# A change to a kernel

A Trainium2 kernel in raw Bass. Each change is traced through the code before it is run; then its result is given, and at the end why.

## The inputs

From the reference program:

~~~python
D_MODEL = 1024
BATCH = 1
SEQ = 256
DEPTH = 2
D_FF = 2816
GDN_HEADS = 8
GDN_DK = 128
GDN_DV = 128
CONV_K = 4
CHUNK = 64
MLA_HEADS = 8
Q_LORA = 384
KV_LORA = 256
QK_NOPE = 128
QK_ROPE = 64
V_HEAD = 128
ROPE_THETA = 10000.0
Q_BLOCK = 128
EPS = 1e-6
N_MOD = 9
GDN_QK = GDN_HEADS * GDN_DK
GDN_V = GDN_HEADS * GDN_DV
GDN_CONV_C = 2 * GDN_QK + GDN_V
MLA_QK = QK_NOPE + QK_ROPE
IN_SIZES = (GDN_CONV_C, GDN_V, GDN_HEADS, GDN_HEADS, Q_LORA, KV_LORA, QK_ROPE, D_MODEL, D_MODEL)
N_IN = GDN_CONV_C + GDN_V + 2 * GDN_HEADS + Q_LORA + KV_LORA + QK_ROPE + 2 * D_MODEL
MEM_LEN = 256
RMS_EPS = 1e-6
NEG_INF = -1e30
FOX_HEAD_DIM = 64
FOX_HEADS = (D_MODEL // 2) // FOX_HEAD_DIM
DIFF_QK_DIM = 64
DIFF_V_DIM = 2 * DIFF_QK_DIM
DIFF_HEADS = (D_MODEL // 2) // DIFF_V_DIM
ATTN_IN_WIDTH = 3 * FOX_HEADS * FOX_HEAD_DIM + FOX_HEADS + DIFF_HEADS * (4 * DIFF_QK_DIM + DIFF_V_DIM)
MLSTM_HEADS = 4
MLSTM_V_DIM = D_MODEL // MLSTM_HEADS
MLSTM_QK_DIM = MLSTM_V_DIM // 2
def setup_inputs(seed=0):
    out = dict(first_inputs(seed))
    for name, value in second_inputs(seed + 1).items():
        if name != "x":
            out[name + "_2"] = value
    return out
def setup_inputs(seed=0):
    import zlib
    import numpy as np
    out = dict(_drawn_inputs(seed))
    spreads = {}
    factors = {'mla_q_lat_gain': 7.07,
     'mla_kv_lat_gain': 3.098,
     'mla_q_norm': 7.186,
     'mla_k_norm': 7.267,
     'mix_norm_2': 4.035,
     'xattn_norm_2': 8.0,
     'mem_norm_2': 8.0,
     'ffn_norm_2': 4.45,
     'diff_lq2_2': 4.779,
     'diff_lk2_2': 8.0,
     'diff_subln_2': 7.915,
     'mlstm_b_i_2': 8.0,
     'mlstm_head_norm_2': 8.0,
     'ffn_conv_b_2': 4.237,
     'final_norm_2': 2.812}
    for name, (base, spread) in spreads.items():
        noise = np.random.default_rng([zlib.crc32(name.encode()), seed]).standard_normal(out[name].shape)
        drawn = base * np.exp(spread * noise) if base else spread * noise
        out[name] = __import__('jax').numpy.asarray(drawn.astype(out[name].dtype))
    for name, factor in factors.items():
        out[name] = (out[name] * factor).astype(out[name].dtype)
    return out
~~~

## The kernel

This version passes the check below. Parts that the changes do not touch are left out, as marked.

~~~python
from contextlib import ExitStack
import math
import numpy as np
import concourse.bass as bass
from concourse import mybir
F32 = mybir.dt.float32
I32 = mybir.dt.int32
ALU = mybir.AluOpType
ACT = mybir.ActivationFunctionType
AXX = mybir.AxisListType.X
P = 128
T = 256
D = 1024
KD = D // P
DEPTH = 2
DFF = 2816
NF = DFF // P
EPS = 1e-6
RING = 7
TPS = 16
NEG = -1e30
GH = 8
MH = 8
FH = 8
# ... lines 25 to 30 stand in the diff
SLABS_2 = 2 * (9 + 4 + 4 + 16 + 33)
SLABS = DEPTH * SLABS_1 + SLABS_2
# ... lines 33 to 40 left out
def columns(table):
    at, out = 0, {}
# ... lines 43 to 45 left out
    return out, at
C1, N1 = columns(_C1)
C2, N2 = columns(_C2)
# ... lines 49 to 55 stand in the diff
        self.before = {n: 0 for n in PER_LAYER}
        self.local = {n: 0 for n in PER_LAYER}
    def enter(self, layer):
# ... lines 59 to 61 left out
        self.layer = layer
# ... lines 63 to 69 left out
        self.layer = None
    def value(self, name, more=0):
        v = self.before[name] + self.local[name] + more
        return v if self.layer is None else self.layer * PER_LAYER[name] + v
    def next(self, name, n=1):
        self.local[name] += n
        return self.value(name)
def build(nc, wstream, xT, memT, pos, par1, par2, pars, const, outT):
    ctx = ExitStack()
    with ctx:
# ... lines 80 to 86 left out
        sq = sb("sq", [P, KD, T])
# ... lines 88 to 92 left out
        mods = sb("mods", [P, 72])
        mulc = sb("mulc", [P, 48])
# ... lines 95 to 100 left out
        small = sb("small", [P, 256])
# ... lines 102 to 105 left out
        psum = ctx.enter_context(nc.psum_tensor("psum", [P, 8, 512], F32))
# ... lines 107 to 109 left out
        ones, ident, upper, rot = K("ones"), K("ident"), K("upper"), K("rot")
        level = [kst[:, CK["levels"][0] + P * s:CK["levels"][0] + P * (s + 1)] for s in range(7)]
        half = [kst[:, CK["half"][0] + P * s:CK["half"][0] + P * (s + 1)] for s in range(2)]
        def C(name, j=0):
            a = C1[name][0] + j
            return p1c[:, a:a + 1]
        def L2(layer, name, j=0):
            a = C2[name][0] + j
            return p2[:, layer, a:a + 1]
        def S(name, j=0):
            a = CS[name][0] + j
            return psm[:, a:a + 1]
        def area(at, *shape):
            n = int(np.prod(shape))
            v = arena[:, at:at + n]
            if len(shape) == 1:
                return v
            names = "abcd"[:len(shape)]
            kw = {m: s for m, s in zip(names, shape)}
            return v.rearrange(f"p ({' '.join(names)}) -> p {' '.join(names)}", **kw)
# ... lines 130 to 132 left out
        qkv = area(0, 24, T)
        zg = area(6144, 8, T)
        gates = area(8192, 16, T)
        lat = area(12288, 6, T)
        ba = area(13824, 2, T)
        TMP = 14336
        MT = area(TMP, 8, P)
# ... lines 140 to 146 stand in the diff
        vn = area(TMP + 8192, 8, P)
        RB = area(TMP + 9216, 4, P)
        ktok = area(TMP + 9728, 4, P)
        SB = area(TMP + 10240, 4, P)
# ... lines 151 to 159 left out
        LB = area(TMP + 6144, 2, 2, 2, T)
# ... lines 161 to 178 left out
        slab_used = sem("slab_used")
        bank_free = sem("bank_free")
        products_for_dve = sem("products_for_dve")
        products_for_act = sem("products_for_act")
        operands_of_dve = sem("operands_of_dve")
        inputs_for_act = sem("inputs_for_act")
        operands_of_act = sem("operands_of_act")
        functions_for_dve = sem("functions_for_dve")
# ... lines 187 to 194 left out
        def col(at, b, n=1):
# ... lines 196 to 230 left out
        def _(sp):
# ... lines 232 to 258 left out
        def _(pe):
            cnt = Count()
            at = [0, 0]
            def slab_wait(i, more=0):
                turn = 16 * (i // RING + 1 + (0 if cnt.layer is not None else at[1]))
                v = turn if cnt.layer is None else cnt.layer * (16 * TURNS_1) + turn
                pe.wait_ge(landed[i % RING], v + more)
            def tile_at(slot, t, n=P):
                return ring[:, slot, t * P:t * P + n]
            def fresh():
                pe.wait_ge(bank_free, cnt.value("bank_free"))
            def linear(nt, kt, rhs, event=None, tps=TPS, burst=False):
                fresh()
                left = nt * kt
                t = 0
                job = 0
                for n in range(nt):
                    if n % 2 == 0:
                        if job >= 3 and not burst:
                            pe.wait_ge(bank_free, cnt.value("bank_free", job - 2))
                        job += 1
                    out = psum[:, (job - 1) % 4, (n % 2) * T:(n % 2 + 1) * T]
                    for k in range(kt):
                        if event and n == 0:
                            pe.wait_ge(sems[event], cnt.next(event))
                        if t == 0:
                            slab_wait(at[0])
                        mm = pe.matmul(out, lhsT=tile_at(at[0] % RING, t), rhs=rhs(k), start=k == 0,
                                       stop=k == kt - 1)
                        t += 1
                        left -= 1
                        if t == tps or left == 0:
                            mm.then_inc(slab_used, 1)
                            at[0] += 1
                            t = 0
                cnt.local["bank_free"] += job
# ... lines 295 to 336 left out
            def tokens_out(nslab, lhs):
                fresh()
                for j in range(nslab):
                    slab_wait(at[0])
                    if j >= 3:
                        pe.wait_ge(bank_free, cnt.value("bank_free", j - 2))
                    for t in range(2):
                        for k in range(KD):
                            mm = pe.matmul(psum[:, j % 4, t * T:(t + 1) * T],
                                           lhsT=lhs(k)[:, t * P:(t + 1) * P],
                                           rhs=ring[:, at[0] % RING, k * T:(k + 1) * T], start=k == 0,
                                           stop=k == KD - 1)
# ... lines 349 to 357 stand in the diff
                for b in range(n512):
                    mm = pe.matmul(psum[:, b], lhsT=ones, rhs=src[:, 2 * b:2 * b + 2].rearrange("p a t -> p (a t)"),
                                   start=True, stop=True)
                mm.then_inc(products_for_act, 1)
            def attention(kind):
                units = heads_plan(kind)
                n = len(units)
                for i in range(n + 2):
# ... lines 366 to 383 left out
                    if 0 <= i - 2 < n:
# ... lines 385 to 395 left out
                        if u["out"]:
                            mm.then_inc(products_for_dve, 1)
                pe.wait_ge(operands_of_dve, cnt.next("operands_of_dve"))
            def rows(src, nh, width):
                for i in range(nh):
                    a = i * width
                    mm = pe.matmul(psum[:, a // 512, a % 512:a % 512 + width],
# ... lines 403 to 412 stand in the diff
                                      ident)
                mm.then_inc(products_for_dve, 1)
                for g in range(2):
                    pe.wait_ge(operands_of_dve, cnt.next("operands_of_dve"))
                    for j in range(4):
                        hh = 4 * g + j
                        mm = pe.matmul(psum[:, j], lhsT=ident[:, hh:hh + 1].broadcast_to((P, P)),
                                       rhs=ba[:, :, :].rearrange("p a t -> p (a t)"), start=True, stop=True)
                    mm.then_inc(products_for_dve, 1)
# ... lines 422 to 449 stand in the diff
                                pe.matmul(psum[:, 2 + u // 4, u % 4 * P:(u % 4 + 1) * P], lhsT=TTI[:, u],
                                          rhs=XB[:, u], start=True, stop=True)
# ... lines 452 to 485 stand in the diff
                norm(3)
                linear(12, 3, lambda k: lat[:, k], event="operands_of_dve", tps=12)
                norm(2)
                linear(8, 2, lambda k: lat[:, 3 + k], event="operands_of_dve", burst=True)
                fresh()
                slab_wait(at[0])
# ... lines 492 to 513 left out
                mm.then_inc(products_for_dve, 1)
# ... lines 515 to 521 stand in the diff
                tokens_out(4, lambda k: memn[:, k])
# ... lines 523 to 528 left out
            pe.wait_ge(bank_free, cnt.next("bank_free", 3))
            with pe.Fori(0, DEPTH) as layer:
# ... lines 531 to 534 left out
                at[0] = 12
# ... lines 536 to 552 stand in the diff
                cnt.leave(("bank_free", "operands_of_dve", "operands_of_act"))
            at[:] = [0, DEPTH * TURNS_1]
            norm(KD)
# ... lines 556 to 561 left out
            rows(fr[:, 0], FH, T).then_inc(products_for_dve, 1)
# ... lines 563 to 565 left out
            pe.wait_ge(operands_of_dve, cnt.next("operands_of_dve"))
# ... lines 567 to 577 stand in the diff
            pe.wait_ge(operands_of_dve, cnt.next("operands_of_dve"))
            for t in range(2):
                pe.transpose(psum[:, 5, t * P:(t + 1) * P], fr[:, 1, t * P:(t + 1) * P], ident)
            rows(fr[:, 0], LH, T).then_inc(products_for_dve, 1)
# ... lines 582 to 584 left out
            for i in range(LH):
                for a in range(2):
                    mm = pe.matmul(psum[:, i // 2, i % 2 * T:(i % 2 + 1) * T], lhsT=ones, rhs=sq[:, 2 * i + a],
                                   start=a == 0, stop=a == 1)
# ... lines 589 to 605 stand in the diff
                act.drain()
                E(std[:], std[:], ACT.Exp, scale=-0.5).then_inc(functions_for_dve, 1)
                if shift is not None:
                    for k in range(kt):
                        act.wait_ge(inputs_for_act, cnt.next("inputs_for_act"))
                        E(dst[:, k], dst[:, k], ACT.Identity, bias=shift(k)).then_inc(operands_of_act, 1)
            def roots(nb, scale, dst, squares=None):
                squares = rs8b if squares is None else squares
# ... lines 614 to 623 left out
            def in_place(dst, func, event="functions_for_dve", scale=1.0, bias=0.0):
                act.wait_ge(inputs_for_act, cnt.next("inputs_for_act"))
                E(dst, dst, func, scale=scale, bias=bias).then_inc(sems[event], 1)
# ... lines 627 to 639 left out
            def attention(kind):
                units = heads_plan(kind)
                n = len(units)
                for i in range(n + 1):
                    if i < n:
                        b = i % 2
                        act.wait_ge(inputs_for_act, cnt.next("inputs_for_act"))
                        for m in range(len(units[i]["maps"])):
                            for t in range(2):
                                src = LB[:, b, m, t]
                                if kind == "mem":
                                    src = psum[:, b * 2, t * T:(t + 1) * T]
# ... lines 652 to 680 left out
            def gelu_gates(layer):
                def one(n, s, i):
                    v = cnt.value("inputs_for_act", s + 1)
                    act.wait_ge(inputs_for_act, v if i is None else i * RING + v)
                    a = C2["cb"][0]
                    bias = p2[:, layer, a + s:a + s + 1] if i is None else p2[:, layer, bass.ds(i * RING + (a + s), 1)]
                    E(gate4[:, 0], gate4[:, 0], ACT.Gelu_apprx_tanh, bias=bias).then_inc(functions_for_dve, 1)
# ... lines 688 to 690 left out
                for s in range(NF // RING * RING, NF):
# ... lines 692 to 698 stand in the diff
                return zero8[:, k:k + 1]
            act.wait_ge(inputs_in, 96)
            act.wait_ge(fills_ready, 1)
            E(cond[:], psm[:, CS["c"][0]:CS["c"][1]], ACT.Silu).then_inc(functions_for_dve, 1)
            act.wait_ge(inputs_for_act, cnt.next("inputs_for_act"))
            E(cosT[:], cosT[:], ACT.Sin)
            E(sinT[:], sinT[:], ACT.Sin).then_inc(functions_for_dve, 1)
            with act.Fori(0, DEPTH) as layer:
                cnt.enter(layer)
                act.wait_ge(inputs_for_act, cnt.next("inputs_for_act"))
                E(C("a_neg"), C("a_neg"), ACT.Exp).then_inc(functions_for_dve, 1)
# ... lines 710 to 721 stand in the diff
                in_place(small[:, NEG_EG:NEG_EG + 16], ACT.Exp)
                for g in range(2):
                    act.wait_ge(inputs_for_act, cnt.next("inputs_for_act"))
                    E(DT, DT, ACT.Exp)
                    E(eg, sq4b[:, :, P:T], ACT.Exp).then_inc(functions_for_dve, 1)
                    for s in range(1, 7):
# ... lines 728 to 733 stand in the diff
                norm(2, None, None)
                cnt.local["slab_used"] += 5
                roots(4, 1.0 / 192, rs8b, sq4b)
# ... lines 737 to 743 stand in the diff
            softplus_tail(fr[:, 0], fr[:, 1])
            attention("fox")
            act.wait_ge(inputs_for_act, cnt.next("inputs_for_act"))
            E(col(LAM, 0, 2), col(LAM, 0, 2), ACT.Exp).then_inc(functions_for_dve, 1)
# ... lines 748 to 765 stand in the diff
            V = nc.vector
            D = dve.drain
            TS, TT, STT = V.tensor_scalar, V.tensor_tensor, V.scalar_tensor_tensor
            at = [0]
# ... lines 770 to 772 left out
            def inverse_root(r=None, m=None, rr=None):
                r = std[:] if r is None else r
                m = ms[:] if m is None else m
                dve.wait_ge(functions_for_dve, cnt.next("functions_for_dve"))
# ... lines 777 to 780 left out
                STT(out=m, in0=m, scalar=-0.5, in1=rr, op0=ALU.mult, op1=ALU.mult)
# ... lines 782 to 790 stand in the diff
                           op1=ALU.mult).then_inc(sems["inputs_for_act" if shifted else "operands_of_dve"], 1)
            def jobs(nt, kt, tps=TPS, per=2):
                for j in range((nt + per - 1) // per):
                    n = min(per, nt - per * j)
                    last = (per * j + n) * kt - 1
                    dve.wait_ge(slab_used, cnt.value("slab_used", last // tps + 1))
                    yield per * j, n, psum[:, j % 4, 0:n * T].rearrange("p (a t) -> p a t", a=n)
                cnt.local["slab_used"] += (nt * kt + tps - 1) // tps
# ... lines 799 to 805 stand in the diff
                        last = TT(x[:, n0:n0 + n], x[:, n0:n0 + n], b, ALU.add)
                    else:
                        for a in range(n):
# ... lines 809 to 814 stand in the diff
                dve.wait_ge(landed[slab % RING], v if i is None else i * 32 + v)
# ... lines 816 to 825 left out
            def swiglu(ada=False):
                step = 2 if ada else 1
                cnt.local["slab_used"] += 0
                def one(s, i):
# ... lines 830 to 838 left out
                    dst = hidden[:, s] if i is None else hidden[:, bass.ds(i * RING + s, 1)].rearrange("p a t -> p (a t)")
# ... lines 840 to 845 left out
                if ada:
                    done = NF // RING * RING
# ... lines 848 to 864 left out
            def conv_taps(dst, src, taps):
                nt = len(taps)
                first = 4 - nt
# ... lines 868 to 882 left out
            def attention(kind, scale):
                units = heads_plan(kind)
                n = len(units)
                def stage(i):
# ... lines 887 to 889 left out
                    for m in range(nm):
                        s = psum[:, b * 2 + m].rearrange("p (a t) -> p a t", a=2)
                        dst = LB[:, b, m]
# ... lines 893 to 968 left out
            def delta_rule():
                U8 = upper.unsqueeze(1).broadcast_to((P, 8, P))
                I8 = ident.unsqueeze(1).broadcast_to((P, 8, P))
                def lev(s):
# ... lines 973 to 981 stand in the diff
                TS(ba[:, 1], ba[:, 1], 0.0, None, ALU.max)
# ... lines 983 to 1003 left out
                for g in range(2):
# ... lines 1005 to 1011 left out
                    last.then_inc(inputs_for_act, 1)
                    dve.wait_ge(functions_for_dve, cnt.next("functions_for_dve"))
                    TT(DT, DT, U8, ALU.mult)
                    TT(qe, qkv[:, 4 * g:4 * g + 4, P:T], eg, ALU.mult)
# ... lines 1016 to 1043 stand in the diff
                    D()
# ... lines 1045 to 1059 stand in the diff
                        bc = BC + 8 + 4 * g + j
# ... lines 1061 to 1075 stand in the diff
            def mla():
                norm(lat[:, 0:3], 3, lambda k: C("q_lat_gain", k), lat, shifted=False)
                copy_out(12, 3, lambda a, n: area(a * T, n, T), tps=12)
                norm(lat[:, 3:5], 2, lambda k: C("kv_lat_gain", k), lat[:, 3:5], shifted=False)
                for j in range(4):
                    dve.wait_ge(slab_used, cnt.value("slab_used", 1))
                    V.tensor_copy(kn[:, 2 * j:2 * j + 2], psum[:, j].rearrange("p (a t) -> p a t", a=2)).then_inc(bank_free, 1)
# ... lines 1083 to 1124 left out
                    TT(krs[r, i], kr[r], rs8[r, i], ALU.mult)
# ... lines 1126 to 1132 stand in the diff
                for n0, n, b in jobs(8, KD):
                    V.tensor_copy(xv[:, :, n0 * P:n0 * P + T], b).then_inc(bank_free, 1)
# ... lines 1135 to 1141 stand in the diff
                    V.tensor_copy(cbuf[:, :, 3:3 + T],
                                                  psum[:, s % RING % 4].rearrange("p (a t) -> p a t", a=2)).then_inc(bank_free, 1)
# ... lines 1144 to 1152 left out
                    dst = hidden[:, s] if i is None else hidden[:, bass.ds(i * RING + s, 1)].rearrange("p a t -> p (a t)")
# ... lines 1154 to 1198 left out
            with dve.Fori(0, DEPTH) as layer:
# ... lines 1200 to 1203 left out
                for n in range(12):
                    if n >= 2:
                        dve.wait_ge(slab_used, cnt.value("slab_used", n - 1))
# ... lines 1207 to 1209 left out
                norm(x, KD, lambda k: mulc[:, k:k + 1], h)
# ... lines 1211 to 1217 stand in the diff
                        V.tensor_copy(zg[:, n0 - 24:n0 - 22], b).then_inc(bank_free, 1)
                    else:
                        V.tensor_copy(ba[:, 0], b[:, 0])
                        TS(ba[:, 1], b[:, 1], C("dt"), None, ALU.add).then_inc(bank_free, 1)
                D()
# ... lines 1223 to 1232 stand in the diff
                mla()
                for n0, n, b in jobs(8, KD):
                    v = gates[:, 8 + n0:8 + n0 + n]
                    TT(v, v, b, ALU.mult)
# ... lines 1237 to 1245 stand in the diff
            V.memset(kz, 0.0)
            V.memset(va, 0.0)
            D()
            for n0, n, b in jobs(17, KD):
                if n0 < 8:
                    V.tensor_copy(qa[:, n0:n0 + n], b).then_inc(bank_free, 1)
# ... lines 1252 to 1305 left out
            residual(KD, None)
# ... lines 1307 to 1313 stand in the diff
                    V.tensor_copy(og[:, n0 - 8:n0 - 6], b).then_inc(bank_free, 1)
                else:
                    TS(fr[:, 0], b[:, 0], S("b_i"), None, ALU.add)
                    TS(fr[:, 1], b[:, 1], S("b_f"), None, ALU.add).then_inc(bank_free, 1)
            D()
            D().then_inc(inputs_for_act, 1)
            D().then_inc(inputs_for_act, 1)
# ... lines 1321 to 1338 left out
            TT(sq[:], h[:], h[:], ALU.mult).then_inc(operands_of_dve, 1)
# ... lines 1340 to 1344 left out
                TT(h[:, k], h[:, k], og[:, k], ALU.mult).then_inc(operands_of_dve, 1)
# ... lines 1346 to 1353 stand in the diff
            D().then_inc(result_ready, 1)
# ... lines 1355 to 1361 left out
def slabs_of(*parts, tps=TPS):
    tiles = np.concatenate([p.reshape(-1, P, P) for p in parts])
# ... lines 1364 to 1381 left out
def lay_out(i):
    w = []
    par1, par2 = [], []
    for l in range(DEPTH):
# ... lines 1386 to 1391 left out
        at = np.cumsum([0, 3072, 1024, 8, 8, 384, 256, 64, 1024, 1024])
        qkv, z, b, a, ql, kl, kp, ga, gb = (win[:, at[n]:at[n + 1]] for n in range(9))
# ... lines 1394 to 1414 left out
    for l in range(DEPTH):
        if l == 0:
            win = np.asarray(i["attn_w_in_2"][0])
            at = np.cumsum([0, 512, 512, 512, 8, 512, 512, 512])
# ... lines 1419 to 1422 left out
        else:
            win = np.asarray(i["mlstm_w_in_2"][0])
            at = np.cumsum([0, 1024, 1024, 4, 4, 1024])
# ... lines 1426 to 1487 left out
~~~

## The check

Each version is built for the chip and then run in the instruction-level simulator with its race detector on. The run must end, and the outputs must be finite and agree with the reference within bounds. A version can fail by a data race, a semaphore race, a deadlock, NaN or inf, wrong values, a read of memory that it has not written, or a refusal by the build. The simulator fills memory that was never written with NaN and refuses most reads of bytes that still belong to an earlier tile.

## Change 1, to the kernel above

~~~diff
--- before.py
+++ after.py
@@ -25,6 +25,8 @@
 DH = 4
 LH = 4
 XH = 4
+FILL_NORMS = (32, 24)
+FILL_DECAY, FILL_T, FILL_X = 16, 4, 4
 XSCALE = 1.0 / 16
 LAMBDA_INIT = 0.8 - 0.6 * math.exp(0.0)
 SLABS_1 = 36 + 33 + 17 + 3 + 8 + 4 + 3 + 2 + 4 + 4 + 33
@@ -49,7 +51,7 @@
 CS, NS = columns(_CS)
 CK, NK = columns(_CK)
 PER_LAYER = dict(slab_used=SLABS_1, bank_free=106, products_for_dve=46, products_for_act=30,
-                 operands_of_dve=97, operands_of_act=44, inputs_for_act=52, functions_for_dve=82)
+                 operands_of_dve=107, operands_of_act=52, inputs_for_act=60, functions_for_dve=82)
 class Count:
     def __init__(self):
         self.layer = None
@@ -140,7 +142,7 @@
         TI = area(TMP + 1024, 8, P)
         TTI = area(TMP + 2048, 8, P)
         XB = area(TMP + 3072, 8, P)
-        EB = area(TMP + 4096, 8, P)
+        EBS = [area(TMP + 4096, 8, P), area(TMP + 9216, 8, P)]
         QK = area(TMP + 5120, 8, P)
         DT = area(TMP + 6144, 8, P)
         vtok = area(TMP + 7168, 8, P)
@@ -349,9 +351,12 @@
                     mm.then_inc(slab_used, 1)
                     at[0] += 1
                 cnt.local["bank_free"] += nslab
-            def norm(kt):
-                pe.wait_ge(operands_of_dve, cnt.next("operands_of_dve"))
+            def norm(kt, squared=False):
+                if not squared:
+                    pe.wait_ge(operands_of_dve, cnt.next("operands_of_dve"))
                 for k in range(kt):
+                    if squared and k % 2 == 0:
+                        pe.wait_ge(operands_of_act, cnt.next("operands_of_act"))
                     mm = pe.matmul(psum[:, 7, 0:T], lhsT=ones, rhs=sq[:, k], start=k == 0, stop=k == kt - 1)
                 mm.then_inc(products_for_act, 1)
             def sum_heads(n512, src):
@@ -403,10 +408,31 @@
                                    lhsT=ident[:, i:i + 1].broadcast_to((P, P)), rhs=src, start=True,
                                    stop=True)
                 return mm
+            def filler():
+                total, base, first = 22 * KD, cnt.value("bank_free"), at[0]
+                done = [0]
+                def fill(tiles):
+                    for f in range(done[0], min(done[0] + tiles, total)):
+                        job, n, k = f // TPS, f // KD % 2, f % KD
+                        if f % TPS == 0:
+                            slab_wait(first + job)
+                            if job >= 2:
+                                pe.wait_ge(bank_free, base + (job - 1))
+                        mm = pe.matmul(psum[:, 6 + job % 2, n * T:(n + 1) * T],
+                                       lhsT=tile_at((first + job) % RING, f % TPS), rhs=h[:, k], start=k == 0,
+                                       stop=k == KD - 1)
+                        if f % TPS == TPS - 1:
+                            mm.then_inc(slab_used, 1)
+                    done[0] = min(done[0] + tiles, total)
+                at[0] += 11
+                cnt.local["bank_free"] += 11
+                return fill
             def delta_rule():
-                for _ in range(2):
+                fill = filler()
+                for tiles in FILL_NORMS:
                     pe.wait_ge(operands_of_dve, cnt.next("operands_of_dve"))
                     sum_heads(4, sq)
+                    fill(tiles)
                 pe.wait_ge(operands_of_dve, cnt.next("operands_of_dve"))
                 for a in range(4):
                     mm = pe.transpose(psum[:, 5, a * P:(a + 1) * P], ba[:, a // 2, a % 2 * P:(a % 2 + 1) * P],
@@ -422,28 +448,30 @@
                     for u in range(8):
                         j, c = u // 2, u % 2
                         kk = qkv[:, 8 + 4 * g + j, c * P:(c + 1) * P]
-                        qq = qkv[:, 4 * g + j, c * P:(c + 1) * P]
-                        pe.matmul(psum[:, 4 + u // 4, u % 4 * P:(u % 4 + 1) * P], lhsT=kk, rhs=kk,
-                                  start=True, stop=True)
-                        mm = pe.matmul(psum[:, 6 + u // 4, u % 4 * P:(u % 4 + 1) * P], lhsT=kk, rhs=qq,
+                        mm = pe.matmul(psum[:, 4 + u // 4, u % 4 * P:(u % 4 + 1) * P], lhsT=kk, rhs=kk,
                                        start=True, stop=True)
                     mm.then_inc(products_for_dve, 1)
+                    fill(FILL_DECAY)
                     pe.wait_ge(operands_of_dve, cnt.next("operands_of_dve"))
                     for u in range(8):
+                        pe.transpose(psum[:, u // 4, u % 4 * P:(u % 4 + 1) * P], TTI[:, u], ident)
+                    for u in range(8):
                         j, c = u // 2, u % 2
-                        pe.transpose(psum[:, 6 + u // 4, u % 4 * P:(u % 4 + 1) * P],
-                                     qkv[:, 16 + 4 * g + j, c * P:(c + 1) * P], ident)
-                    for j in range(4):
-                        pe.transpose(psum[:, 5, j * P:(j + 1) * P], qkv[:, 8 + 4 * g + j, 0:P], ident)
-                    for u in range(8):
-                        mm = pe.transpose(psum[:, u // 4, u % 4 * P:(u % 4 + 1) * P], TTI[:, u], ident)
+                        pe.matmul(psum[:, 2 + u // 4, u % 4 * P:(u % 4 + 1) * P],
+                                  lhsT=qkv[:, 8 + 4 * g + j, c * P:(c + 1) * P],
+                                  rhs=qkv[:, 4 * g + j, c * P:(c + 1) * P], start=True, stop=True)
+                        mm = pe.transpose(psum[:, 4 + u // 4, u % 4 * P:(u % 4 + 1) * P],
+                                          qkv[:, 16 + 4 * g + j, c * P:(c + 1) * P], ident)
                     mm.then_inc(products_for_dve, 1)
+                    fill(FILL_T)
                     for s in range(1, 7):
                         pe.wait_ge(operands_of_dve, cnt.next("operands_of_dve"))
                         for u in range(8):
-                            mm = pe.matmul(psum[:, u // 4, u % 4 * P:(u % 4 + 1) * P], lhsT=EB[:, u],
+                            mm = pe.matmul(psum[:, u // 4, u % 4 * P:(u % 4 + 1) * P], lhsT=EBS[s % 2][:, u],
                                            rhs=TI[:, u], start=True, stop=True)
                         mm.then_inc(products_for_act, 1)
+                        fill(FILL_X)
+                        pe.wait_ge(operands_of_dve, cnt.next("operands_of_dve"))
                         pe.wait_ge(operands_of_act, cnt.next("operands_of_act"))
                         for u in range(8):
                             if s < 6:
@@ -452,34 +480,38 @@
                             mm = pe.matmul(psum[:, 4 + u // 4, u % 4 * P:(u % 4 + 1) * P], lhsT=XB[:, u],
                                            rhs=TTI[:, u], start=True, stop=True)
                         mm.then_inc(products_for_dve, 1)
+                        fill(FILL_T)
                     pe.wait_ge(operands_of_dve, cnt.next("operands_of_dve"))
                     for j in range(4):
-                        mm = pe.matmul(psum[:, 0, j * P:(j + 1) * P], lhsT=TTI[:, 2 * j], rhs=RB[:, j],
+                        pe.matmul(psum[:, 0, j * P:(j + 1) * P], lhsT=TTI[:, 2 * j], rhs=RB[:, j],
+                                  start=True, stop=True)
+                    for j in range(4):
+                        mm = pe.transpose(psum[:, 1, j * P:(j + 1) * P], qkv[:, 8 + 4 * g + j, 0:P], ident)
+                    mm.then_inc(products_for_dve, 1)
+                    pe.wait_ge(operands_of_dve, cnt.next("operands_of_dve"))
+                    for j in range(4):
+                        mm = pe.matmul(psum[:, 2, j * P:(j + 1) * P], lhsT=ktok[:, j], rhs=RB[:, j],
                                        start=True, stop=True)
                     mm.then_inc(products_for_dve, 1)
                     pe.wait_ge(operands_of_dve, cnt.next("operands_of_dve"))
                     for j in range(4):
-                        mm = pe.matmul(psum[:, 1, j * P:(j + 1) * P], lhsT=ktok[:, j], rhs=RB[:, j],
-                                       start=True, stop=True)
-                    mm.then_inc(products_for_dve, 1)
-                    pe.wait_ge(operands_of_dve, cnt.next("operands_of_dve"))
-                    for j in range(4):
-                        mm = pe.matmul(psum[:, 2, j * P:(j + 1) * P], lhsT=qkv[:, 8 + 4 * g + j, P:T],
+                        mm = pe.matmul(psum[:, 3, j * P:(j + 1) * P], lhsT=qkv[:, 8 + 4 * g + j, P:T],
                                        rhs=SB[:, j], start=True, stop=True)
                     mm.then_inc(products_for_dve, 1)
                     pe.wait_ge(operands_of_dve, cnt.next("operands_of_dve"))
                     for j in range(4):
-                        mm = pe.matmul(psum[:, 3, j * P:(j + 1) * P], lhsT=TTI[:, 2 * j + 1], rhs=RB[:, j],
+                        mm = pe.matmul(psum[:, 0, j * P:(j + 1) * P], lhsT=TTI[:, 2 * j + 1], rhs=RB[:, j],
                                        start=True, stop=True)
                     mm.then_inc(products_for_dve, 1)
                     pe.wait_ge(operands_of_dve, cnt.next("operands_of_dve"))
                     for u in range(8):
                         j, c = u // 2, u % 2
-                        out = psum[:, 6 + u // 4, u % 4 * P:(u % 4 + 1) * P]
+                        out = psum[:, 4 + u // 4, u % 4 * P:(u % 4 + 1) * P]
                         mm = pe.matmul(out, lhsT=vn[:, u], rhs=QK[:, u], start=True, stop=c == 0)
                         if c == 1:
                             mm = pe.matmul(out, lhsT=SB[:, j], rhs=qe[:, j], start=False, stop=True)
                     mm.then_inc(products_for_dve, 1)
+                fill(22 * KD)
                 pe.wait_ge(operands_of_dve, cnt.next("operands_of_dve"))
                 sum_heads(4, sq)
             def mla():
@@ -515,7 +547,7 @@
                 pe.wait_ge(operands_of_dve, cnt.next("operands_of_dve"))
                 attention("mla")
             def cross(layer):
-                norm(KD)
+                norm(KD, True)
                 linear(8, KD, lambda k: h[:, k], event="operands_of_act")
                 norm(KD)
                 linear(8, KD, lambda k: memn[:, k], event="operands_of_act")
@@ -536,17 +568,15 @@
                 norm(KD)
                 pairs(lambda k: h[:, k], "operands_of_act", ada=True)
                 linear(8, NF, lambda k: hidden[:, k])
-                norm(KD)
+                norm(KD, True)
                 linear(34, KD, lambda k: h[:, k], event="operands_of_act")
-                linear(6, KD, lambda k: h[:, k])
-                linear(16, KD, lambda k: h[:, k])
                 fresh()
                 delta_rule()
                 linear(8, KD, lambda k: h[:, k], event="operands_of_dve")
                 mla()
                 linear(8, KD, lambda k: h[:, k])
                 linear(8, KD, lambda k: gates[:, 8 + k])
-                norm(KD)
+                norm(KD, True)
                 pairs(lambda k: h[:, k], "operands_of_act")
                 linear(8, NF, lambda k: hidden[:, k])
                 assert at[0] == SLABS_1, at[0]
@@ -567,11 +597,11 @@
             sum_heads(2, sq)
             linear(8, KD, lambda k: h[:, k], event="operands_of_dve")
             cross(0)
-            norm(KD)
+            norm(KD, True)
             pairs(lambda k: h[:, k], "operands_of_act")
             pe.wait_ge(operands_of_dve, cnt.next("operands_of_dve"))
             linear(8, NF, lambda k: hidden[:, k])
-            norm(KD)
+            norm(KD, True)
             linear(18, KD, lambda k: h[:, k], event="operands_of_act")
             tokens_out(4, lambda k: h[:, k])
             fresh()
@@ -589,17 +619,21 @@
             mm.then_inc(products_for_act, 1)
             linear(8, KD, lambda k: h[:, k], event="operands_of_dve")
             cross(1)
-            norm(KD)
+            norm(KD, True)
             pairs(lambda k: h[:, k], "operands_of_act")
             pe.wait_ge(operands_of_dve, cnt.next("operands_of_dve"))
             linear(8, NF, lambda k: hidden[:, k])
-            norm(KD)
+            norm(KD, True)
             assert at[0] == SLABS_2, at[0]
         @block.scalar
         def _(act):
             cnt = Count()
             E = nc.scalar.activation
-            def norm(kt, shift, dst):
+            def norm(kt, shift, dst, squared=False):
+                if squared:
+                    for k in range(0, kt, 2):
+                        act.wait_ge(inputs_for_act, cnt.next("inputs_for_act"))
+                        E(sq[:, k:k + 2], x[:, k:k + 2], ACT.Square).then_inc(operands_of_act, 1)
                 act.wait_ge(products_for_act, cnt.next("products_for_act"))
                 E(std[:], psum[:, 7, 0:T], ACT.Ln, bias=epsc[:, 0:1], scale=1.0 / (kt * P))
                 E(ms[:], psum[:, 7, 0:T], ACT.Identity, bias=epsc[:, 0:1], scale=1.0 / (kt * P))
@@ -692,7 +726,7 @@
                     one(s, s, None)
                 cnt.local["inputs_for_act"] += NF
             def cross(layer):
-                norm(KD, zeros, h)
+                norm(KD, zeros, h, True)
                 norm(KD, zeros, memn)
                 attention("mem")
             def zeros(k):
@@ -710,12 +744,11 @@
                 cnt.local["slab_used"] += 12
                 norm(KD, lambda k: mods[:, k:k + 1], h)
                 swiglu_gate(ada=True)
-                norm(KD, lambda k: mods[:, 24 + k:25 + k], h)
+                norm(KD, lambda k: mods[:, 24 + k:25 + k], h, True)
                 conv_silu(12)
                 softplus_tail(ba[:, 1], std[:])
                 in_place(ba[:, 0], ACT.Sigmoid)
                 in_place(zg, ACT.Silu)
-                in_place(gates, ACT.Sigmoid)
                 cnt.local["slab_used"] += 17 + 3 + 8
                 roots(4, 1.0, sq4b)
                 roots(4, 1.0, sq4b)
@@ -728,6 +761,7 @@
                         act.wait_ge(products_for_act, cnt.next("products_for_act"))
                         E(XB.rearrange("p (b a) t -> p b (a t)", a=4), psum[:, 0:2, :], ACT.Identity
                           ).then_inc(operands_of_act, 1)
+                in_place(gates, ACT.Sigmoid)
                 roots(4, 1.0 / P, sq4b)
                 cnt.local["slab_used"] += 4
                 norm(3, None, None)
@@ -737,7 +771,7 @@
                 roots(4, 1.0 / 192, rs8b, sq4b)
                 attention("mla")
                 cnt.local["slab_used"] += 8
-                norm(KD, lambda k: mods[:, 48 + k:49 + k], h)
+                norm(KD, lambda k: mods[:, 48 + k:49 + k], h, True)
                 swiglu_gate()
                 cnt.leave(("slab_used", "products_for_act", "inputs_for_act"))
             norm(KD, zeros, h)
@@ -748,18 +782,18 @@
             attention("diff")
             roots(2, 1.0 / P, sq4b[:, 0:2])
             cross(0)
-            norm(KD, zeros, h)
+            norm(KD, zeros, h, True)
             gelu_gates(0)
-            norm(KD, zeros, h)
+            norm(KD, zeros, h, True)
             conv_silu(4)
             softplus_tail(fr[:, 1], std[:])
             in_place(og, ACT.Sigmoid)
             attention("mlstm")
             roots(2, 1.0 / 256, sq4b[:, 0:2])
             cross(1)
-            norm(KD, zeros, h)
+            norm(KD, zeros, h, True)
             gelu_gates(1)
-            norm(KD, None, None)
+            norm(KD, None, None, True)
         @block.vector
         def _(dve):
             cnt = Count()
@@ -782,9 +816,10 @@
                 D()
                 STT(out=r, in0=m, scalar=1.5, in1=r, op0=ALU.add, op1=ALU.mult)
                 D()
-            def norm(src, kt, gain, dst, shifted=True):
-                D()
-                TT(sq[:, 0:kt], src[:, 0:kt], src[:, 0:kt], ALU.mult).then_inc(operands_of_dve, 1)
+            def norm(src, kt, gain, dst, shifted=True, squared=False):
+                if not squared:
+                    D()
+                    TT(sq[:, 0:kt], src[:, 0:kt], src[:, 0:kt], ALU.mult).then_inc(operands_of_dve, 1)
                 inverse_root()
                 for k in range(kt):
                     STT(out=dst[:, k], in0=src[:, k], scalar=gain(k), in1=std[:], op0=ALU.mult,
@@ -799,7 +834,7 @@
             def copy_out(nt, kt, dst, tps=TPS):
                 for n0, n, b in jobs(nt, kt, tps):
                     V.tensor_copy(dst(n0, n), b).then_inc(bank_free, 1)
-            def residual(nt_kt, gcol):
+            def residual(nt_kt, gcol, squares=True):
                 D()
                 for n0, n, b in jobs(KD, nt_kt):
                     if gcol is None:
@@ -809,6 +844,8 @@
                             last = STT(out=x[:, n0 + a], in0=b[:, a], scalar=mulc[:, gcol + n0 + a:gcol + n0 + a + 1],
                                        in1=x[:, n0 + a], op0=ALU.mult, op1=ALU.add)
                     last.then_inc(bank_free, 1)
+                    if squares:
+                        D().then_inc(inputs_for_act, 1)
                 D()
             def ada_products(slab, b, i=None, far=1):
                 v = cnt.layer * (16 * TURNS_1) + 16 * (slab // RING + 1)
@@ -973,9 +1010,19 @@
                     return level[s].unsqueeze(1).broadcast_to((P, 8, P))
                 def two(b):
                     return psum[:, b:b + 2, :].rearrange("p b (a t) -> p (b a) t", a=4)
-                for t, s in ((0, float(P) ** -0.5), (8, 1.0)):
+                first, moved = cnt.value("slab_used"), [0]
+                def evacuate(tiles):
+                    before = moved[0] // TPS
+                    moved[0] = min(moved[0] + tiles, 22 * KD)
+                    for job in range(before, moved[0] // TPS):
+                        dve.wait_ge(slab_used, first + (job + 1))
+                        dst = lat[:, 2 * job:2 * job + 2] if job < 3 else gates[:, 2 * job - 6:2 * job - 4]
+                        V.tensor_copy(dst, psum[:, 6 + job % 2].rearrange("p (a t) -> p a t", a=2)
+                                      ).then_inc(bank_free, 1)
+                for n, (t, s) in enumerate(((0, float(P) ** -0.5), (8, 1.0))):
                     v = qkv[:, t:t + 8]
                     TT(sq[:], v, v, ALU.mult).then_inc(operands_of_dve, 1)
+                    evacuate(FILL_NORMS[n])
                     inverse_root(sq[:], ms8, rs8)
                     STT(out=v, in0=v, scalar=s, in1=sq[:], op0=ALU.mult, op1=ALU.mult)
                     D()
@@ -1016,28 +1063,33 @@
                     D()
                     dve.wait_ge(products_for_dve, cnt.next("products_for_dve"))
                     TT(MT, two(4), DT, ALU.mult)
-                    TT(QK, two(6), DT, ALU.mult)
                     D()
                     TT(MT.rearrange("p (j c) t -> p j (c t)", c=2), MT.rearrange("p (j c) t -> p j (c t)", c=2),
                        rows[:, :, T:2 * T], ALU.mult)
                     D()
-                    TT(EB, MT, lev(0), ALU.mult)
-                    D()
-                    TT(TTI, I8, EB, ALU.subtract).then_inc(operands_of_dve, 1)
+                    TT(EBS[0], MT, lev(0), ALU.mult)
+                    TT(EBS[1], MT, lev(1), ALU.mult)
+                    D()
+                    TT(TTI, I8, EBS[0], ALU.subtract).then_inc(operands_of_dve, 1)
+                    evacuate(FILL_DECAY)
                     dve.wait_ge(products_for_dve, cnt.next("products_for_dve"))
-                    V.tensor_copy(TI, two(0))
-                    V.tensor_copy(vtok, two(6))
-                    V.tensor_copy(ktok, psum[:, 5, :].rearrange("p (a t) -> p a t", a=4))
-                    TT(EB, MT, lev(1), ALU.mult).then_inc(operands_of_dve, 1)
+                    V.tensor_copy(TI, two(0)).then_inc(operands_of_dve, 1)
+                    TT(QK, two(2), DT, ALU.mult)
+                    V.tensor_copy(vtok, two(4)).then_inc(operands_of_dve, 1)
+                    evacuate(FILL_T)
                     for s in range(1, 7):
+                        if s < 6:
+                            D()
+                            TT(EBS[(s + 1) % 2], MT, lev(s + 1), ALU.mult)
+                        evacuate(FILL_X)
+                        D()
                         dve.wait_ge(products_for_dve, cnt.next("products_for_dve"))
                         if s < 6:
-                            TT(TI, TI, two(2), ALU.subtract)
-                            TT(EB, MT, lev(s + 1), ALU.mult)
-                            D()
+                            TT(TI, TI, two(2), ALU.subtract).then_inc(operands_of_dve, 1)
                             TT(TTI, TTI, two(4), ALU.subtract).then_inc(operands_of_dve, 1)
                         else:
                             TT(TTI, TTI, two(4), ALU.subtract)
+                        evacuate(FILL_T)
                     for j in range(4):
                         bc = BC + 4 * g + j
                         last = TS(RB[:, j], vtok[:, 2 * j], small[:, bc:bc + 1], None, ALU.mult)
@@ -1045,15 +1097,16 @@
                     D().then_inc(operands_of_dve, 1)
                     dve.wait_ge(products_for_dve, cnt.next("products_for_dve"))
                     V.tensor_copy(vn[:, 0:8:2], psum[:, 0, :].rearrange("p (a t) -> p a t", a=4))
+                    V.tensor_copy(ktok, psum[:, 1, :].rearrange("p (a t) -> p a t", a=4))
                     for j in range(4):
                         last = TS(RB[:, j], psum[:, 0, j * P:(j + 1) * P], DT[:, 2 * j, P - 1:P], None, ALU.mult)
                     last.then_inc(operands_of_dve, 1)
                     dve.wait_ge(products_for_dve, cnt.next("products_for_dve"))
-                    V.tensor_copy(SB, psum[:, 1, :].rearrange("p (a t) -> p a t", a=4)).then_inc(operands_of_dve, 1)
+                    V.tensor_copy(SB, psum[:, 2, :].rearrange("p (a t) -> p a t", a=4)).then_inc(operands_of_dve, 1)
                     dve.wait_ge(products_for_dve, cnt.next("products_for_dve"))
                     for j in range(4):
                         ng = NEG_EG + 8 + 4 * g + j
-                        STT(out=RB[:, j], in0=psum[:, 2, j * P:(j + 1) * P], scalar=small[:, ng:ng + 1],
+                        STT(out=RB[:, j], in0=psum[:, 3, j * P:(j + 1) * P], scalar=small[:, ng:ng + 1],
                             in1=vtok[:, 2 * j + 1], op0=ALU.mult, op1=ALU.add)
                     D()
                     for j in range(4):
@@ -1061,15 +1114,20 @@
                         last = TS(RB[:, j], RB[:, j], small[:, bc:bc + 1], None, ALU.mult)
                     last.then_inc(operands_of_dve, 1)
                     dve.wait_ge(products_for_dve, cnt.next("products_for_dve"))
-                    V.tensor_copy(vn[:, 1:8:2], psum[:, 3, :].rearrange("p (a t) -> p a t", a=4)).then_inc(operands_of_dve, 1)
+                    V.tensor_copy(vn[:, 1:8:2], psum[:, 0, :].rearrange("p (a t) -> p a t", a=4)).then_inc(operands_of_dve, 1)
                     dve.wait_ge(products_for_dve, cnt.next("products_for_dve"))
-                    to_o = V.tensor_copy(h[:, 4 * g:4 * g + 4].rearrange("p a t -> p (a t)").rearrange("p (b t) -> p b t", b=2), psum[:, 6:8, :])
+                    to_o = V.tensor_copy(qkv[:, 4 * g:4 * g + 4].rearrange("p a t -> p (a t)").rearrange("p (b t) -> p b t", b=2), psum[:, 4:6, :])
                     if g == 0:
                         to_o.then_inc(operands_of_dve, 1)
                     D()
-                TT(sq[:], h[:], h[:], ALU.mult).then_inc(operands_of_dve, 1)
+                evacuate(22 * KD)
+                cnt.local["slab_used"] += 11
+                D()
+                D().then_inc(inputs_for_act, 1)
+                TT(sq[:], qkv[:, 0:8], qkv[:, 0:8], ALU.mult).then_inc(operands_of_dve, 1)
+                cnt.local["functions_for_dve"] += 1
                 inverse_root(sq[:], ms8, rs8)
-                STT(out=h[:], in0=h[:], scalar=C("out_gain"), in1=sq[:], op0=ALU.mult, op1=ALU.mult)
+                STT(out=h[:], in0=qkv[:, 0:8], scalar=C("out_gain"), in1=sq[:], op0=ALU.mult, op1=ALU.mult)
                 D()
                 for k in range(KD):
                     TT(h[:, k], h[:, k], zg[:, k], ALU.mult).then_inc(operands_of_dve, 1)
@@ -1126,7 +1184,7 @@
                 D().then_inc(operands_of_dve, 1)
                 attention("mla", 192.0 ** -0.5)
             def cross(layer):
-                norm(x, KD, lambda k: L2(layer, "xattn", k), h)
+                norm(x, KD, lambda k: L2(layer, "xattn", k), h, squared=True)
                 copy_out(8, KD, lambda a, n: xq[:, a:a + n])
                 norm(memx, KD, lambda k: L2(layer, "mem", k), memn)
                 copy_out(8, KD, lambda a, n: xk[:, a:a + n])
@@ -1135,7 +1193,7 @@
                 attention("mem", XSCALE)
                 residual(KD, None)
             def conv_ffn(layer):
-                norm(x, KD, lambda k: L2(layer, "ffn", k), h)
+                norm(x, KD, lambda k: L2(layer, "ffn", k), h, squared=True)
                 def one(s, i):
                     v = cnt.value("slab_used", s + 1)
                     dve.wait_ge(slab_used, v if i is None else i * RING + v)
@@ -1211,7 +1269,7 @@
                 swiglu(ada=True)
                 modulation([1, 2], 5)
                 residual(NF, 24)
-                norm(x, KD, lambda k: mulc[:, 8 + k:9 + k], h)
+                norm(x, KD, lambda k: mulc[:, 8 + k:9 + k], h, squared=True)
                 conv_layer(12, lambda j, n: C("conv", 24 * j + n), qkv)
                 for n0, n, b in ((n0 + 24, n, b) for n0, n, b in jobs(10, KD)):
                     if n0 < 32:
@@ -1223,10 +1281,7 @@
                 D().then_inc(inputs_for_act, 1)
                 D().then_inc(inputs_for_act, 1)
                 D().then_inc(inputs_for_act, 1)
-                copy_out(6, KD, lambda a, n: lat[:, a:a + n])
-                copy_out(16, KD, lambda a, n: gates[:, a:a + n])
-                D().then_inc(inputs_for_act, 1)
-                dve.wait_ge(functions_for_dve, cnt.next("functions_for_dve", 12 + 4))
+                dve.wait_ge(functions_for_dve, cnt.next("functions_for_dve", 12 + 3))
                 delta_rule()
                 for n0, n, b in jobs(8, KD):
                     TT(gates[:, n0:n0 + n], gates[:, n0:n0 + n], b, ALU.mult).then_inc(bank_free, 1)
@@ -1237,9 +1292,9 @@
                     D()
                     TT(v, v, gates[:, n0:n0 + n], ALU.add).then_inc(bank_free, 1)
                 residual(KD, 32)
-                norm(x, KD, lambda k: mulc[:, 16 + k:17 + k], h)
+                norm(x, KD, lambda k: mulc[:, 16 + k:17 + k], h, squared=True)
                 swiglu()
-                residual(NF, 40)
+                residual(NF, 40, squares=False)
                 cnt.leave(("slab_used", "products_for_dve", "functions_for_dve"))
             D().then_inc(first_stack_done, 1)
             norm(x, KD, lambda k: L2(0, "mix", k), h)
@@ -1307,7 +1362,7 @@
             dve.wait_ge(mem_in, 16)
             cross(0)
             conv_ffn(0)
-            norm(x, KD, lambda k: L2(1, "mix", k), h)
+            norm(x, KD, lambda k: L2(1, "mix", k), h, squared=True)
             conv_layer(4, lambda j, n: S("mconv", 8 * j + n), qkv)
             for n0, n, b in ((n0 + 8, n, b) for n0, n, b in jobs(10, KD)):
                 if n0 < 16:
@@ -1346,8 +1401,6 @@
             residual(KD, None)
             cross(1)
             conv_ffn(1)
-            D()
-            TT(sq[:], x[:], x[:], ALU.mult).then_inc(operands_of_dve, 1)
             inverse_root()
             for k in range(KD):
                 scaled(h[:, k], x[:, k], S("final", k), std[:])
~~~

### Trace

1. The diff, in order.
   - Constants `FILL_*`. `PER_LAYER`: operands_of_dve 97→107, operands_of_act 44→52, inputs_for_act 52→60.
   - `EB` becomes `EBS`, whose second half sits at TMP+9216.
   - PE `norm(squared)` waits on operands_of_act for every second k.
   - `filler` puts 22 output tiles in banks 6 and 7.
   - The PE delta rule is re-banked, with two operands_of_dve waits per level.
   - ACT `norm` squares `x` into `sq`. The `gates` sigmoid moves to after the groups.
   - DVE: `norm` and `residual` change, `evacuate` is new, the level loop is reordered, and the output goes to `qkv[:, 0:8]`.
   - The final DVE square is dropped.

2. Filler tiles. The old `linear(6)` and `linear(16)` used 48 and 128 tiles, or 3+8 slabs. The filler has 176 tiles, with job=f//16, n=f//8%2, k=f%8: 11 slabs in the same order. `at[0] += 11` and `bank_free += 11` keep the totals. `evacuate` sends jobs 0..2 to lat 0:6, job 3 to gates 0:2 and job 10 to gates 14:16. Coverage is exact.

3. Can the interleaving break accumulation? n=0 finishes its 8 tiles before n=1 issues its `start`. The Trainium skill's PSUM page says a start clears bits, not data, over the bank, so the finished half is safe. The other matmuls between partial fills use banks 0 to 5. Closed.

4. Bank reuse in 6 and 7. Job j waits `base + (job - 1)`, meaning jobs 0..j-2 are evacuated. Bank 7's earlier user is the norm; ACT read it before h existed, and `linear(34)` depended on h. DVE waits `first + (job + 1)` before it reads job j. `first` is taken after 12+5=17 slabs, as on PE.

5. Can the two sides deadlock?
   - `fill(32)` runs jobs 0 and 1 with no free-bank wait; DVE evacuates both after its `sq` increment.
   - `fill(24)` covers tiles 32..55. Job 2 needs base+1 and job 3 needs base+2, both given. DVE then moves job 2 (56//16=3).
   - Group 0 adds 16+4+6*8=68, reaching 124. Group 1's fill(16) covers 124..139. Job 8 at f=128 needs base+7; job 6 ended at tile 112, in an earlier call.
   - Group 1 goes 140, 144, then +8 per level, reaching 176 at s=4. Both sides clamp with `min`.
   - No cycle.

6. `EBS[1]` spans TMP+9216..10240, exactly RB plus ktok. It is read on PE at s=1,3,5. RB is written after DVE's s=6 products wait, and ktok after a later wait. The Trainium skill's TensorE page states that matmuls complete in program order, so the s=5 read is over. In group 1, `EBS[1]` is written after products waits that cover the last reads of RB and ktok. Closed.

7. Level loop. Before s=1 DVE gives two increments: TI copied, then QK and vtok done. PE's first wait frees banks 0,1 and covers TI; its second frees banks 2 to 5. At s=1 DVE writes `EBS[0]` while PE reads `EBS[1]`. At s=2 it writes `EBS[1]`, after s=1's products proved that read complete. At s=5 it writes `EBS[0]` with level 6 for s=6. Is TTI overwritten under PE? The next X product reads only EBS and TI; TTI is read after the second wait. XB is rewritten only after the next products_for_act, behind the earlier XB reads. Each DVE read-modify-write has a `D()` before it. Closed.

8. The tail. Bank 0 and bank 1 (ktok transposes) were last read by ACT into XB, and PE waited for operands_of_act. Bank 2 holds S and bank 3 the next product; both were last read at s=5. Bank 0 is reused after the RB increment, behind the vn copy. Banks 4 and 5 were last read by TTI at s=6. At g=1 the kk products enter 4 and 5 after `to_o`'s increment at g=0. At g=0, bank 5's transposes precede the operands wait at the top of the group; the DVE read between is left out.

9. QK is now formed one phase later. `DT` is not rewritten in between, and q is intact: group g's output overwrites only q heads 4g..4g+3, after QK and qe exist. Group 1's q is at 4..7. `h` stays constant for the filler, and DVE writes it only after `evacuate(22 * KD)`. Could ms8 or rs8 alias h? The old final `inverse_root(sq[:], ms8, rs8)` ran with h live, so no. The layout of qe and eg is left out.

10. Counts.
    - operands_of_dve: two squared norms per layer give -2, and six more per group give +12, so 97+10=107. PE waits change identically.
    - operands_of_act and inputs_for_act: +4 for each of two norms, +8 each.
    - functions_for_dve: 12+4 becomes 12+3, and `cnt.local["functions_for_dve"] += 1` later covers the moved sigmoid, so 82 stays.
    - inputs_for_act order in the delta rule: small exp, g=0, g=1, then the gates `D().then_inc`, matching ACT's `in_place` order. The final `inverse_root` waits past the sigmoid too.

11. Squares. `residual` has four jobs and gives four drained increments; ACT takes four for k=0,2,4,6. Inside the layer, `residual(NF, 24)` and `residual(KD, 32)` are each followed by a squared norm on all three engines, and the third passes `squares=False` before an unsquared norm. After the loop the first norm is unsquared. cross(0), ffn 0, mix 1, cross(1), ffn 1 and final are squared on ACT and PE. On DVE five take `squared=True` and the final one is a bare `inverse_root`. The memory norm keeps its DVE square. conv_ffn's residual call is left out; the default argument fits it.

12. Does ACT overwrite `sq` while something reads it? The printed projections feeding residuals read h, hidden or gates, not `sq`. cross's last projection is left out. Earlier DVE uses are drained by `residual`'s leading `D()`, and PE's sums of `sq` precede those projections. PE reads `sq[:, k]` after the wait that covers its pair. Square reads x after the drain for its pair, and DVE does not rewrite those columns in that residual. The Trainium skill's ScalarE page lists square among the activation functions, with FP32 internal compute, and cheap functions as filler in every set.

13. Legality: the new DVE copies read one PSUM tensor input, and `TT(QK, two(2), DT)` has one PSUM input. Outputs are fp32. `qkv[:, 4*g:4*g+4]` is 1024 contiguous elements, equal to banks 4:6. The arena does not grow, as TMP+9216 was already in use.

14. Weighing. No printed line leaves a reader ahead of its writer, and the counters balance on every engine. The riskiest new access is `EBS[1]` over RB and ktok; DVE's products wait at s=6 before the RB writes closes it. What remains includes the unprinted qe/eg layout and cross's last operand. The forecast is that the version passes.

Verdict before the run: it passes the check (chance of passing: 85 in 100).

### Result

The version passed the check.

## Why change 1 passed

A near version failed with a data race:

~~~text
RaceCondition: Single-core race (core 0)
WRITE(sq) without proper synchronization with prior op READ(sq) which is PE instruction #1485, but this WRITE is only synchronized with PE instructions through #1484.
Prior Instruction I-1993 :  PE Matmult wait:S[operands_of_dve]>=R[PE_tmp_1990] out=[dt.float32@psum_set:[[4096, 128], [1, 512]]] in=[dt.float32@sq_set:[[2048, 128], [1, 512]], dt.float32@kst_set:[[2689, 128], [1, 128]]] start_tensor_calc=True stop_tensor_calc=True tile_size=(128, 128) tile_position=(0, 0) 
[cut]
~~~

From that version to this one:

~~~diff
--- before.py
+++ after.py
@@ -52,5 +52,5 @@
 CK, NK = columns(_CK)
 PER_LAYER = dict(slab_used=SLABS_1, bank_free=106, products_for_dve=46, products_for_act=30,
-                 operands_of_dve=107, operands_of_act=52, inputs_for_act=60, functions_for_dve=81)
+                 operands_of_dve=107, operands_of_act=52, inputs_for_act=60, functions_for_dve=82)
 class Count:
     def __init__(self):
@@ -1117,5 +1117,5 @@
                     V.tensor_copy(vn[:, 1:8:2], psum[:, 0, :].rearrange("p (a t) -> p a t", a=4)).then_inc(operands_of_dve, 1)
                     dve.wait_ge(products_for_dve, cnt.next("products_for_dve"))
-                    to_o = V.tensor_copy(h[:, 4 * g:4 * g + 4].rearrange("p a t -> p (a t)").rearrange("p (b t) -> p b t", b=2), psum[:, 4:6, :])
+                    to_o = V.tensor_copy(qkv[:, 4 * g:4 * g + 4].rearrange("p a t -> p (a t)").rearrange("p (b t) -> p b t", b=2), psum[:, 4:6, :])
                     if g == 0:
                         to_o.then_inc(operands_of_dve, 1)
@@ -1125,7 +1125,8 @@
                 D()
                 D().then_inc(inputs_for_act, 1)
-                TT(sq[:], h[:], h[:], ALU.mult).then_inc(operands_of_dve, 1)
+                TT(sq[:], qkv[:, 0:8], qkv[:, 0:8], ALU.mult).then_inc(operands_of_dve, 1)
+                cnt.local["functions_for_dve"] += 1
                 inverse_root(sq[:], ms8, rs8)
-                STT(out=h[:], in0=h[:], scalar=C("out_gain"), in1=sq[:], op0=ALU.mult, op1=ALU.mult)
+                STT(out=h[:], in0=qkv[:, 0:8], scalar=C("out_gain"), in1=sq[:], op0=ALU.mult, op1=ALU.mult)
                 D()
                 for k in range(KD):
~~~

The most fragile place is the wait before the last `inverse_root(sq[:], ms8, rs8)` of the delta rule. The `gates` sigmoid now gives its `functions_for_dve` increment after the groups and before `roots(4, 1.0 / P, sq4b)`. DVE issues `D().then_inc(inputs_for_act, 1)`, which lets the sigmoid run, and then squares into `sq`. `cnt.local["functions_for_dve"] += 1` makes `inverse_root` wait past the sigmoid for the roots increment, which follows PE's sums over `sq`. The constant 82 keeps the per-layer base right.

The near version lacked that line and had 81. The sigmoid alone could then meet DVE's wait, and DVE could rewrite `sq` during `sum_heads(4, sq)`. The message fits: the prior op is a PE matmul with `kst` as one operand and 512 columns of `sq`, waiting on `operands_of_dve`. The writer knew PE only through #1484, likely group 1's last output matmul, whose `products_for_dve` increment DVE had waited for: the filler tiles run out at s=4 of group 1, so the closing `fill(22 * KD)` issues none. The message does not name the writer; DVE's `inverse_root` is likely. The rule comes from the code: increments that one engine's compute instructions make on one semaphore are counted in order, so a skipped one must still be counted.

The near version also wrote group 0's output to `h` after 124 of 176 filler tiles, while later tiles read `h[:, k]`. That would give wrong values. Writing to `qkv` prevents it.

On a chip. No chip run of this version is shown, and a pass in the simulator leaves that open.

The trace in hindsight. The forecast was right. Step 10 decided it: it gave the late sigmoid to `cnt.local["functions_for_dve"] += 1` and noted that the final `inverse_root` waits past it. Step 9 closed the `h` risk.

Step 5 has one slip: "job 6 ended at tile 112". Job 6 is tiles 96 to 111, so its last tile is 111; the conclusion stands.

The other counts recompute: 124, 140, 144 and 176 tiles, and 107, 52, 60 and 82 increments.

Steps 8, 9, 11 and 12 rested partly on left-out lines: the read of bank 5, the layout of `qe` and `eg`, `conv_ffn`'s residual, and cross's last projection. The pass settles these for the simulator. Step 14 ranked `EBS[1]` riskiest, while the near run failed at `sq`.

To carry over. When an increment on a shared counting semaphore is moved later past other waits, recount every wait between the old and new places, and check that the next wait cannot be met by the moved increment alone. When matmuls are interleaved into a phase, also check that their operand is not that phase's output buffer.
